# Two-layer transformer trunk: windowed attention, matrix-memory heads, indexed sparse latent attention

A Trainium2 kernel in raw Bass, and a series of changes to it. Each change is traced through the code, then its result is given.

Weights stream from HBM as numbered panels into two `raw` buffers; ScalarE writes a rounded part to `wh`, VectorE or GpSimd writes the remainder to `wl`, and TensorE forms each panel, apart from the four that start at `U0`, in `B[0]` or `B[1]` from three products with the split activations `hh` and `hl`. Loads wait on `lo_done`, `split_hi` on `raw_in` and `mm_done`, `split_lo` on `hi_done`, and `main_panel` on `lo_done` and `evac_done`, so a panel reuses a slot only after the panel two before it has left. The even layer runs eight attention pairs and four memory heads. The odd layer builds a latent, scores keys with eight index heads, keeps the top keys as a mask and runs sixteen heads, with the weight transposes, values and output of one head placed between the tiles of the next head's panels. Every engine has its own in-order program, and counting semaphores such as `h_hi`, `cat_ok`, `p_ok` and `rl_ok` order them.

## The inputs

The reference program's inputs, by name, type and shape:

~~~text
x: float32 [1, 512, 2048]
rel_bias: float32 [32, 16]
norm_even: float32 [1, 2048]
w_in_even: float32 [1, 2048, 6664]
a_q_norm: float32 [1, 64]
a_k_norm: float32 [1, 64]
a_sinks: float32 [1, 16]
b_conv_w: float32 [1, 4, 1024]
b_conv_b: float32 [1, 1024]
b_i_bias: float32 [1, 4]
b_f_bias: float32 [1, 4]
b_out_norm: float32 [1, 1024]
w_out_even: float32 [1, 2048, 2048]
norm_odd: float32 [1, 2048]
w_in_odd: float32 [1, 2048, 5192]
c_kv_norm: float32 [1, 512]
c_w_uk: float32 [1, 512, 128]
c_w_uv: float32 [1, 16, 512, 128]
c_q_norm: float32 [1, 128]
c_k_norm: float32 [1, 128]
w_out_odd: float32 [1, 2048, 2048]
~~~

## The kernel

This version passes the check below. Parts that the changes do not touch are left out, as marked.

~~~python
from contextlib import ExitStack
import numpy as np
import concourse.bass as bass
from concourse import mybir
F32 = mybir.dt.float32
F32R = mybir.dt.float32r
BF16 = mybir.dt.bfloat16
BYTES = {F32: 4, F32R: 4, BF16: 2}
ALU = mybir.AluOpType
ACT = mybir.ActivationFunctionType
AX = mybir.AxisListType.X
P = 128
D = 2048
T = 512
KT = D // P
TT = T // P
EPS = 1e-6
NEG = -1e30
POOL_TILES = range(6, 14)
MIX_ORDER = [0, 6, 1, 7, 2, 8, 3, 9, 4, 10, 5, 11, 12, 13, 14, 15]
LO_BEFORE = [0, KT, 2 * KT - len(POOL_TILES), 3 * KT - len(POOL_TILES)]
UNROLL = 4
TAKEN = -3e38
FUTURE = -1e38
A_DIM, A_PAIRS, A_KV = 64, 8, 4
M_HEADS, M_QK, M_V = 4, 128, 256
C_HEADS, C_DIM, C_LAT, C_IH, C_ID, TOPK = 16, 128, 512, 8, 64, 128
LT = C_LAT // P
K0 = 0
GATES = 4
# ... lines 31 to 33 left out
IKW = E0 + KT
IQ0 = IKW + 1
CKV = IQ0 + 4
# ... lines 37 to 40 left out
NPANEL = F0 + KT
NCOL = 0
def _cols(n):
    global NCOL
    NCOL += n
    return NCOL - n
G_EVEN = _cols(KT)
G_ODD = _cols(KT)
G_AQ = _cols(1)
G_AK = _cols(1)
G_LAT = _cols(LT)
G_CQ = _cols(1)
G_CK = _cols(1)
SINKS = _cols(8 * A_PAIRS)
I_BIAS = _cols(1)
F_BIAS = _cols(1)
M_PAR = _cols(12 * M_HEADS)
IDENT, BLOCK1, ONES, HEAD1, NCONST = 0, 128, 256, 384, 386
NREL = 640
NBUCKET = 32
class Panel:
    def __init__(self, base, j=0, per=0):
        self.n = base + per * j
        self.slot = base % 2
        self.fills = base // 2 + (per // 2) * j + 1
        self.primed = not isinstance(self.n, int) or self.n >= 2
class OwnSteps:
    def __init__(self, eng, sem):
        self.eng, self.sem, self.base, self.k = eng, sem, 0, 0
    def mark(self, ins):
        ins.then_inc(self.sem, 1)
        self.k += 1
    def settle(self):
        self.eng.wait_ge(self.sem, self.base + self.k)
    def link(self, ins):
        self.mark(ins)
        self.settle()
    def enter(self, i, first, per):
        self.start = self.base + self.k
        self.base, self.k, self.per = self.start + (i - first) * per, 0, per
    def leave(self, count):
        assert self.k == self.per, (self.k, self.per)
        self.base, self.k = self.start + count * self.per, 0
# ... lines 84 to 100 left out
EVEN, ODD = Unit(True), Unit(False)
def trunk_program(nc, panels, xT, cols_in, const_src, onehot_in, rel_in, wuk_src, outT):
    x1T = nc.dram_tensor("x1T", (KT, P, T), F32, kind="Internal").ap()
    tab_d = nc.dram_tensor("tab_d", (16, NREL), F32, kind="Internal").ap()
    toep_d = nc.dram_tensor("toep_d", (16, P, T), F32, kind="Internal").ap()
    top = [-(-nc.sbuf_base // 64) * 64]
    def fixed(name, shape, dt=F32):
        size = int(np.prod(shape[1:])) * BYTES[dt]
        t = nc.alloc_sbuf_tensor_at(name, shape, dt, offset=top[0])
        top[0] += -(-size // 32) * 32
        return t
# ... lines 112 to 194 left out
    G = [zm(f"G{i}", [P, T]) for i in range(2)]
    em = zm("em", [P, T])
    E = zm("E", [P, 1280])
# ... lines 198 to 204 left out
    V = zo("V", [P, TT, C_HEADS * C_DIM])
# ... lines 206 to 247 left out
    SC_AT = {1: 0, 2: 256, 3: 640}
    EOFF = [0, 512, 896, 1152]
# ... lines 250 to 253 left out
    def col(c, n=1):
        return cols[:, c:c + n]
    with ExitStack() as ctx:
        B = [ctx.enter_context(nc.psum_tensor(f"B{i}", [P, T], F32)) for i in range(8)]
        def sem(name):
            return ctx.enter_context(nc.semaphore(name))
# ... lines 260 to 283 left out
        def u_of(u, j):
            return j if u.even else A_PAIRS + j
        def pt_of(u, j):
            return 4 * j if u.even else 4 * A_PAIRS + ODD.banks * j
# ... lines 288 to 290 left out
            def load(pn):
                if pn.primed:
                    sp.wait_ge(lo_done, pn.n - 1)
                sp.dma_start(raw[pn.slot][:, :, :].rearrange("p k c -> p (k c)"),
                             panels[bass.ds(pn.n, 1), :, :].rearrange("a p n -> p (a n)")).then_inc(raw_in[pn.slot], 16)
# ... lines 296 to 306 left out
        def _(pool):
# ... lines 308 to 325 left out
            def load_bias_a(j):
                pool.dma_start(bias_a[:, :, :], toep_d[bass.ds(2 * j, 2), :, 256:512].rearrange("a p n -> p a n"))\
                    .then_inc(bias_in, 16)
            def mask_bias_a(unit):
                pool.wait_ge(bias_in, 16 * unit)
                pool.tensor_tensor(bias_a[:, :, :], bias_a[:, :, :], wm[:, :].unsqueeze(1).to_broadcast([P, 2, 256]),
                                   ALU.add).then_inc(bias_ok, 1)
# ... lines 333 to 338 left out
            with pool.Fori(1, M_HEADS + 1) as made:
                pool.wait_ge(cat_ok, A_PAIRS)
                pool.wait_ge(m_E, made)
                for s in range(TT):
# ... lines 343 to 346 left out
            def act_lo2(phase):
                for k in POOL_TILES:
                    pool.wait_ge(h_hi, KT * phase + MIX_ORDER.index(k) + 1)
                    pool.tensor_tensor(hl[:, k, :], xs[:, k, :], hh[:, k, :].bitcast(F32), ALU.subtract)\
                        .then_inc(h_lo2, 1)
            act_lo2(1)
            def load_res(src, m, s):
                pool.dma_start(res[s][:, :], src[bass.ds(m, 1), :, :].rearrange("a p n -> p (a n)"))\
                    .then_inc(res_in[s], 16)
# ... lines 356 to 359 left out
            def even_out(i, last=False):
                for s in range(2):
# ... lines 362 to 369 left out
                    add = pool.tensor_tensor(ssum[:, :], ssum[:, :], ptmp[:, :], ALU.add)
                    add.then_inc(x1_ss, 1) if last and s else own.link(add)
            with pool.Fori(0, KT // 2 - 1) as i:
                own.enter(i, 0, 4)
# ... lines 374 to 379 left out
            def load_bias_c(h):
                for b, t, _, w, _, _, c in ODD.blocks:
                    pool.dma_start(bias_c[:, c:c + w], toep_d[bass.ds(h, 1), :, T - w:T].rearrange("a p n -> p (a n)"))\
                        .then_inc(bias_in, 16)
            def mask_bias_c(h):
                pool.wait_ge(bias_in, 16 * A_PAIRS + 64 * h + 64)
                pool.tensor_tensor(bias_c[:, :], bias_c[:, :], mask_c[:, :], ALU.add).then_inc(bias_ok, 1)
            load_bias_c(0)
            pool.wait_ge(iw_ok, 1)
            t = TT - 1
            dst = sc[:, SC_AT[t]:SC_AT[t] + T]
            for h in range(C_IH):
                pool.wait_ge(rl_ok, C_IH * 2 + h + 1)
                r = rl[h % 4][:, :]
                if h == 0:
                    pool.tensor_scalar(dst, r, iwt[:, t, h:h + 1], None, ALU.mult).then_inc(rl_used3, 1)
                else:
                    own.link(pool.tensor_scalar(r, r, iwt[:, t, h:h + 1], None, ALU.mult))
                    pool.tensor_tensor(dst, dst, r, ALU.add).then_inc(rl_used3, 1)
                pool.wait_ge(rl_used3, h + 1)
            pool.wait_ge(lo_done, U0)
            for n in range(U0, O0 + 3):
                pool.wait_ge(hi_done, n + 1)
                pool.tensor_tensor(wl[n % 2][:, :, :], raw[n % 2][:, :, :], wh[n % 2][:, :, :].bitcast(F32),
                                   ALU.subtract).then_inc(lo_done, 1)
            pool.wait_ge(mask_ok, 1)
            mask_bias_c(0)
            with pool.Fori(1, C_HEADS) as h:
                pool.wait_ge(negm_ok, A_PAIRS + h)
                load_bias_c(h)
                mask_bias_c(h)
            act_lo2(3)
            pool.wait_ge(pv_mm, A_PAIRS + C_HEADS)
            load_res(x1T, 0, 0)
            load_res(x1T, 1, 1)
            def odd_out(i, last=False):
                for s in range(2):
                    m = 2 * i + s
                    pool.wait_ge(evac_done, F0 + m + 1)
                    pool.dma_start(outT[bass.ds(m, 1), :, :].rearrange("a p n -> p (a n)"), yt[s][:, :])\
                        .then_inc(y_out[s], 16)
                    if not last:
                        load_res(x1T, m + 2, s)
# ... lines 423 to 428 left out
        def _(pe):
            def mm(out, lhsT, rhs, start=True, stop=True):
                return nc.tensor.matmul(out, lhsT, rhs, start=start, stop=stop)
            def wait_tile(phase, k):
                if phase in (1, 3) and k in POOL_TILES:
                    pe.wait_ge(h_lo2, len(POOL_TILES) * (phase // 2) + POOL_TILES.index(k) + 1)
                else:
                    mine = k if phase in (0, 2) or k < POOL_TILES[0] else k - len(POOL_TILES)
                    pe.wait_ge(h_lo, LO_BEFORE[phase] + mine + 1)
            def main_panel(pn, conv=None, between=None, tiles=range(KT)):
                if tiles[0] == 0:
                    pe.wait_ge(lo_done, pn.n + 1)
                    if pn.primed:
                        pe.wait_ge(evac_done, pn.n - 1)
                acc, w1, w2 = B[pn.slot], wh[pn.slot], wl[pn.slot]
                for k in tiles:
                    if between and k in between:
                        between[k]()
                    if conv is not None:
                        wait_tile(conv, k)
                    mm(acc[:, :], w1[:, k, :], hh[:, k, :], k == 0, False)
                    mm(acc[:, :], w1[:, k, :], hl[:, k, :], False, False)
                    last = mm(acc[:, :], w2[:, k, :], hh[:, k, :], False, k == KT - 1)
                if tiles[-1] == KT - 1:
                    last.then_inc(mm_done, 1)
            def transpose4(bank, src, rows_=P):
                for t in range(TT):
                    last = nc.tensor.transpose(bank[:, t * P:t * P + rows_], src[:, t * P:(t + 1) * P],
                                               ident[0:rows_, 0:rows_])
                return last
            def logits(u, j):
                sq = sq_a if u.even else sq_c
                pe.wait_ge(sq_ok, u_of(u, j) + 1)
                for t in range(TT):
                    w = 2 if u.even else 1
                    last = mm(B[6][:, w * t:w * t + w], sq[:, t * P:(t + 1) * P],
                              head1 if u.even else ones[:, 0:1])
                last.then_inc(qss_mm, 1)
                if u.even:
                    pe.wait_ge(q_lo, j + 1)
                for b, t, h, w, bank, c, _ in u.blocks:
                    dst = B[bank][:, c:c + w]
                    tok = slice(t * P, (t + 1) * P)
                    if u.even:
                        keys = bass.ds((j // 2) * T + (t + 1) * P - w, w)
                        mm(dst, qst[:, h, tok], kh[:, :, :].rearrange("p g n -> p (g n)")[:, keys], True, False)
                        last = mm(dst, qst[:, h, tok], kl[:, :, :].rearrange("p g n -> p (g n)")[:, keys], False, True)
                    else:
                        last = mm(dst, q_c[:, tok], kk[:, 0:w])
                last.then_inc(lg_mm, 1)
            def transpose_weights(u, j):
                S = S_a if u.even else S_c
                pe.wait_ge(p_ok, u_of(u, j) + 1)
                n = len(u.pv)
                for i, (b, s, _) in enumerate(u.pv):
                    last = nc.tensor.transpose(B[2 + i // 4][:, (i % 4) * P:(i % 4 + 1) * P], S[:, s:s + P], ident)
                    if i % 4 == 3 or i == n - 1:
                        last.then_inc(pt_mm, 1)
            def weighted_values(u, j):
                PT, n = PT_a if u.even else PT_c, len(u.pv)
                for i, (b, _, vt) in enumerate(u.pv):
                    if i % 4 == 0:
                        pe.wait_ge(pt_ok, pt_of(u, j) + i // 4 + 1)
                    if u.even:
                        rhs = vA[:, vt, bass.ds((j // 2) * A_DIM, A_DIM)]
                    else:
                        rhs = V[:, vt, bass.ds(j * C_DIM, C_DIM)]
                    last = mm(B[6][:, b * u.ow:(b + 1) * u.ow], PT[:, i * P:(i + 1) * P], rhs,
                              i == 0 or u.pv[i - 1][0] != b, i == n - 1 or u.pv[i + 1][0] != b)
                last.then_inc(pv_mm, 1)
            def rest_of_unit(u, j):
                return {0: lambda: transpose_weights(u, j), 6: lambda: weighted_values(u, j),
                        12: lambda: outputs(u, j)}
            def outputs(u, j):
                pe.wait_ge(os_ok, u_of(u, j) + 1)
                transpose4(B[7], os_a if u.even else os_c).then_inc(oT_mm, 1)
            def bias_table():
                pe.wait_ge(tab_in, 32)
                mm(B[2][0:16, 0:512], rel_sb[:, :], once[:, 0:512])
                mm(B[3][0:16, 0:NREL - 512], rel_sb[:, :], once[:, 512:NREL]).then_inc(tab_mm, 1)
# ... lines 509 to 523 left out
                mm(B[2 + p][:, :], block1, ksq[p][:, :]).then_inc(kss_mm, 1)
            pe.wait_ge(evac_done, 3)
            transpose4(B[4], vf[0]).then_inc(vT_mm, 1)
            main_panel(Panel(4))
            pe.wait_ge(evac_done, 4)
            transpose4(B[5], vf[1]).then_inc(vT_mm, 1)
            def gate_columns():
                pe.wait_ge(gate_a, 1)
                for t in range(TT):
                    last = nc.tensor.transpose(B[7][:, 4 * t:4 * t + 4], ga[:, t * P:(t + 1) * P], ident[0:4, 0:4])
                last.then_inc(acol_mm, 1)
            main_panel(Panel(5))
            main_panel(Panel(6), between={8: gate_columns})
            pe.wait_ge(kd_ok, 2)
            pe.wait_ge(vA_ok, 2)
            logits(EVEN, 0)
            def unit(u, base, j):
                main_panel(Panel(base, j, 2))
                main_panel(Panel(base + 1, j, 2), between=rest_of_unit(u, j - 1))
                logits(u, j)
            pe.wait_ge(acol_ok, 1)
            with pe.Fori(1, A_PAIRS) as j:
                unit(EVEN, A0, j)
            def head(h, first=False):
                pn = [Panel(M0 + u, h, 8) for u in range(8)]
                main_panel(pn[0])
                main_panel(pn[1], between=rest_of_unit(EVEN, A_PAIRS - 1) if first else None)
                main_panel(pn[2])
                pe.wait_ge(m_par, h + 1)
# ... lines 553 to 561 left out
                if first:
                    pe.wait_ge(cat_ok, A_PAIRS)
                pe.wait_ge(evac_done, pn[2].n + 1)
                transpose4(B[7], mvf[0]).then_inc(m_vT, 1)
# ... lines 566 to 606 left out
            main_panel(Panel(IKW + 4))
            done = 0
            def index_scores(t, half):
                nonlocal done
                pe.wait_ge(iq_lo, 5)
                w = P * (t + 1)
                for h in range(4 * half, 4 * half + 4):
                    if done >= 4:
                        pe.wait_ge(rl_ok, done - 3)
                    dst, tok = B[2 + done % 4][:, 0:w], slice(t * P, (t + 1) * P)
                    mm(dst, iqst[:, h, tok], ikh[:, 0:w], True, False)
                    mm(dst, iqst[:, h, tok], ikl[:, 0:w], False, True).then_inc(isc_mm, 1)
                    done += 1
            for c in range(3):
                main_panel(Panel(CKV + c), between={5: lambda: index_scores(c + 1, 0),
                                                    11: lambda: index_scores(c + 1, 1)})
            main_panel(Panel(CKV + 3))
            pe.wait_ge(lsq_ok, LT)
            for c in range(LT):
                last = mm(B[6][:, :], ones, latsq[:, c, :], c == 0, c == LT - 1)
            last.then_inc(lss_mm, 1)
            main_panel(Panel(Q0))
            pe.wait_ge(wuk_in, 16)
            pe.wait_ge(lat_ok, LT)
            for c in range(LT):
                last = mm(B[6][:, :], wuk[:, c, :], latf[:, c, :], c == 0, c == LT - 1)
            last.then_inc(ck_mm, 1)
            for g in range(4):
                pn = Panel(U0 + g)
                pe.wait_ge(lo_done, pn.n + 1)
                if g == 0:
                    pe.wait_ge(latl_ok, LT)
                    pe.wait_ge(evac_done, U0)
                    pe.wait_ge(rl_ok, 3 * C_IH)
                if g == 1:
                    pe.wait_ge(cksq_ok, 1)
# ... lines 643 to 647 left out
                for t in range(TT):
# ... lines 649 to 652 left out
                    for c in range(LT):
                        mm(dst, lath[:, c, tok], w1[:, c, :], c == 0, False)
                        mm(dst, lath[:, c, tok], w2[:, c, :], False, False)
                        last = mm(dst, latl[:, c, tok], w1[:, c, :], False, c == LT - 1)
                last.then_inc(mm_done, 1)
            main_panel(Panel(O0 + 1))
            pe.wait_ge(evac_done, O0 + 1)
            pe.wait_ge(kk_ok, 1)
            logits(ODD, 0)
            with pe.Fori(1, C_HEADS) as j:
                unit(ODD, O0, j)
            main_panel(Panel(F0), conv=3, tiles=MIX_ORDER[:-1])
            main_panel(Panel(F0 + 1), tiles=range(KT - 1), between={
                0: lambda: transpose_weights(ODD, C_HEADS - 1), 4: lambda: weighted_values(ODD, C_HEADS - 1),
                8: lambda: outputs(ODD, C_HEADS - 1), 13: lambda: main_panel(Panel(F0), conv=3, tiles=[KT - 1])})
            main_panel(Panel(F0 + 1), tiles=[KT - 1])
            with pe.Fori(1, KT // 2) as i:
                main_panel(Panel(F0, i, 2))
                main_panel(Panel(F0 + 1, i, 2))
        @block.scalar
        def _(act):
            own = OwnSteps(act, act_own)
            A = nc.scalar.activation
            def split_hi(pn):
                act.wait_ge(raw_in[pn.slot], 16 * pn.fills)
                if pn.primed:
                    act.wait_ge(mm_done, pn.n - 1)
                A(wh[pn.slot][:, :, :], raw[pn.slot][:, :, :], ACT.Copy).then_inc(hi_done, 1)
            def act_hi(k, gain=None):
                A(hh[:, k, :], xs[:, k, :], ACT.Copy, scale=col(gain + k) if gain is not None else 1.0)\
                    .then_inc(h_hi, 1)
            def after_q(u, j, first=False, lookahead=True):
                pn = Panel(A0 if u.even else O0, j, 2)
                act.wait_ge(mm_done, pn.n + 1)
                if not first:
                    move_blocks(u, j - 1)
                split_hi(Panel((A0 if u.even else O0) + 2, j, 2))
                act.wait_ge(evac_done, pn.n + 1)
                if u.even:
                    for h in range(2):
                        r = slice(64 * h, 64 * h + 64)
                        ins = A(qst[r, h, :], qf[r, :], ACT.Copy)
                    ins.then_inc(q_hi, 1)
                    A(sq_a[:, :], qf[:, :], ACT.Square).then_inc(sq_ok, 1)
                else:
                    act.wait_ge(pv_mm, u_of(u, j))
                    A(sq_c, q_c[:, :], ACT.Square).then_inc(sq_ok, 1)
            def move_blocks(u, j):
                PT = PT_a if u.even else PT_c
                for i in range(u.banks):
                    act.wait_ge(pt_mm, pt_of(u, j) + i + 1)
                    w = min(T, P * len(u.pv) - i * T)
                    A(PT[:, i * T:i * T + w], B[2 + i][:, 0:w], ACT.Copy).then_inc(pt_ok, 1)
            def after_z(u, j, last=False):
                base = (A0 if u.even else O0) + 1
                S, zf, th = (S_a, zf_a, th_a) if u.even else (S_c, zf_c, th_c)
                n = 8 if u.even else 4
                act.wait_ge(qss_mm, u_of(u, j) + 1)
                A(rtq[:, 0:n], B[6][:, 0:n], ACT.Sqrt, bias=epsc[:, :], scale=u.inv_dim).then_inc(rtq_ok, 1)
                if not last:
                    split_hi(Panel(base + 2, j, 2))
                else:
                    for i, k in enumerate(MIX_ORDER[:12]):
                        act.wait_ge(cat_ok, A_PAIRS + k + 1)
                        act_hi(k)
                        if i == 5:
                            split_hi(Panel(F0 + 1))
                act.wait_ge(evac_done, Panel(base, j, 2).n + 1)
                A(th[:, :], zf[:, :], ACT.Tanh, scale=0.5).then_inc(th_ok, 1)
                act.wait_ge(negm_ok, u_of(u, j) + 1)
                for b, t, h, w, _, _, s in u.blocks:
                    ins = A(S[:, s:s + w], S[:, s:s + w], ACT.Exp, bias=negm[:, b:b + 1],
                            accum_out=sums[:, b:b + 1])
                if u.even:
                    act.wait_ge(sk_ok, j + 1)
                    ins = A(esink[:, :], sink_arg[:, :], ACT.Exp)
                ins.then_inc(p_ok, 1)
            act.wait_ge(cols_ok, 16)
            for c in range(4):
                if c == 0:
                    split_hi(Panel(0))
                act.wait_ge(x_in[c], 16)
                for k in range(4 * c, 4 * c + 4):
                    act_hi(k, G_EVEN)
                if c == 2:
                    split_hi(Panel(1))
            A(sqx[:, :, :], xs[:, 8:12, :], ACT.Square).then_inc(x_sq, 1)
            act.wait_ge(x_sqp, 1)
            A(sq4[:, :, :], xs[:, 12:16, :], ACT.Square).then_inc(x_sq, 1)
            act.wait_ge(ss_mm, 1)
            act.wait_ge(setup, 1)
            A(krt[:, :], B[7][:, :], ACT.Sqrt, bias=epsc[:, :], scale=1.0 / D).then_inc(ss_rt, 1)
            act.wait_ge(tab_mm, 1)
            A(tab[:, 0:512], B[2][0:16, :], ACT.Copy)
            A(tab[:, 512:NREL], B[3][0:16, 0:NREL - 512], ACT.Copy).then_inc(tab_sb, 1)
            for p in range(2):
                split_hi(Panel(2 + p))
                act.wait_ge(evac_done, p + 1)
                A(ksq[p][:, :], kf[p][:, :], ACT.Square).then_inc(ksq_ok, 1)
            for p in range(2):
                split_hi(Panel(4 + p))
                act.wait_ge(kss_mm, p + 1)
                if p:
                    act.wait_ge(kd_ok, 1)
                A(krt[:, :], B[2 + p][:, :], ACT.Sqrt, bias=epsc[:, :], scale=1.0 / A_DIM).then_inc(krt_ok, 1)
                act.wait_ge(vT_mm, p + 1)
                A(vA[:, :, p * P:(p + 1) * P], B[4 + p][:, :].rearrange("p (t d) -> p t d", t=TT),
                  ACT.Copy).then_inc(vA_ok, 1)
                act.wait_ge(kn_ok, p + 1)
                for a in range(2):
# ... lines 763 to 772 left out
            A(acol[:, :].rearrange("p (h t) -> p t h", t=TT), B[7][:, 0:16].rearrange("p (t h) -> p t h", t=TT),
              ACT.Copy).then_inc(acol_ok, 1)
            after_z(EVEN, 0)
            with act.Fori(1, A_PAIRS) as j:
                after_q(EVEN, j)
                after_z(EVEN, j)
            def head(h, first=False, last=False):
                pn = [Panel(M0 + u, h, 8) for u in range(10)]
                def ahead(u):
                    act.wait_ge(mm_done, pn[u].n + 1)
                    split_hi(pn[u + 2])
                for u in range(2):
# ... lines 785 to 787 left out
                    act.wait_ge(m_conv, 2 * h + u + 1)
                    A(cth[:, :], cy[:, :], ACT.Tanh, scale=0.5).then_inc(m_cth, 1)
                ahead(2)
                act.wait_ge(m_bc, h + 1)
                A(em[:, :], B[6][:, :], ACT.Exp, scale=-1.0).then_inc(m_em, 1)
                act.wait_ge(m_T, h + 1)
                for s in range(TT):
# ... lines 795 to 797 left out
                for v in range(2):
                    ahead(3 + v)
                    if v:
                        act.wait_ge(evac_done, pn[4].n + 1)
                        A(tho[0][:, :], ogf[:, :], ACT.Tanh, scale=0.5).then_inc(m_gth, 1)
                    act.wait_ge(m_vT, 2 * h + v + 1)
                    A(vtm[:, :, v * P:(v + 1) * P], B[7][:, :].rearrange("p (t d) -> p t d", t=TT),
                      ACT.Copy).then_inc(m_vA, 1)
                ahead(5)
                act.wait_ge(evac_done, pn[5].n + 1)
                A(tho[1][:, :], ogf[:, :], ACT.Tanh, scale=0.5).then_inc(m_gth, 1)
                act.wait_ge(m_h, h + 1)
                for v in range(2):
# ... lines 811 to 813 left out
                act.wait_ge(evac_done, pn[6].n + 1)
                A(m_th[:, :], ogf[:, :], ACT.Tanh, scale=0.5).then_inc(m_gth, 1)
                act.wait_ge(m_ss, h + 1)
                A(em[:, :], B[5][:, :], ACT.Sqrt, bias=epsc[:, :], scale=1.0 / M_V).then_inc(m_rtk, 1)
                if not last:
                    ahead(7)
                else:
                    act.wait_ge(mm_done, E0)
                    for k in MIX_ORDER[:KT - 2]:
# ... lines 823 to 825 left out
                        if k == 7:
                            act.wait_ge(evac_done, pn[7].n + 1)
                            A(m_th[:, :], ogf[:, :], ACT.Tanh, scale=0.5).then_inc(m_gth, 1)
                    return
                act.wait_ge(evac_done, pn[7].n + 1)
                A(m_th[:, :], ogf[:, :], ACT.Tanh, scale=0.5).then_inc(m_gth, 1)
            head(0, first=True)
            with act.Fori(1, M_HEADS - 1) as h:
# ... lines 834 to 849 left out
            def ahead(n):
                act.wait_ge(mm_done, n + 1)
                split_hi(Panel(n + 2))
            act.wait_ge(ss_mm, 2)
            A(rt_tmp[:, :], B[7][:, :], ACT.Sqrt, bias=epsc[:, :], scale=1.0 / D).then_inc(ss_rt, 1)
            def index_hi(n):
                act.wait_ge(evac_done, n + 1)
# ... lines 857 to 867 left out
            A(iwt[:, :, :].rearrange("p t h -> p (t h)"), B[7][:, 0:TT * C_IH], ACT.Copy,
              scale=float(C_IH) ** -0.5).then_inc(iw_ok, 1)
            for n in range(IKW + 3, CKV):
                ahead(n)
                index_hi(n)
            done = 0
            def relu_scores(t):
                nonlocal done
                for h in range(C_IH):
                    act.wait_ge(isc_mm, done + 1)
                    if done >= 2 * C_IH + 4:
                        act.wait_ge(rl_used3, h - 3)
                    elif done >= 4:
                        act.wait_ge(rl_used, done - 3)
                    A(rl[done % 4][:, 0:P * (t + 1)], B[2 + done % 4][:, 0:P * (t + 1)], ACT.Relu,
                      scale=float(C_ID) ** -0.5).then_inc(rl_ok, 1)
                    done += 1
            relu_scores(1)
            for c in range(LT):
                ahead(CKV + c)
                act.wait_ge(evac_done, CKV + c + 1)
                A(latsq[:, c, :], latf[:, c, :], ACT.Square).then_inc(lsq_ok, 1)
                if c < 2:
                    relu_scores(c + 2)
            act.wait_ge(lss_mm, 1)
            A(latr[:, :], B[6][:, :], ACT.Sqrt, bias=epsc[:, :], scale=1.0 / C_LAT).then_inc(lrt_ok, 1)
            for c in range(LT):
                act.wait_ge(lat_ok, c + 1)
                A(lath[:, c, :], latf[:, c, :], ACT.Copy).then_inc(lath_ok, 1)
            act.wait_ge(ck_mm, 1)
            A(kfc[:, :], B[6][:, :], ACT.Copy)
# ... lines 899 to 902 left out
            for g in range(4):
                if g == 1:
                    act.wait_ge(ckss_mm, 1)
                    A(krc[:, :], B[7][:, :], ACT.Sqrt, bias=epsc[:, :], scale=1.0 / C_DIM).then_inc(ckrt_ok, 1)
                ahead(U0 + g)
                if g == 0:
                    act.wait_ge(rl_used3, C_IH)
                for t in range(TT):
                    ins = A(V[:, t, g * T:(g + 1) * T], B[4 * (g % 2) + t][:, :], ACT.Copy)
                ins.then_inc(evac_done, 1)
            after_z(ODD, 0)
            with act.Fori(1, C_HEADS - 1) as j:
                after_q(ODD, j)
                after_z(ODD, j)
            after_q(ODD, C_HEADS - 1)
            after_z(ODD, C_HEADS - 1, last=True)
            for k in MIX_ORDER[12:KT - 1]:
                act.wait_ge(cat_ok, A_PAIRS + k + 1)
                act_hi(k)
            move_blocks(ODD, C_HEADS - 1)
            act.wait_ge(cat_ok, A_PAIRS + KT)
            act_hi(KT - 1)
            with act.Fori(0, KT // 2 - 1) as i:
                for s in range(2):
                    act.wait_ge(mm_done, F0 + 2 * i + s + 1)
                    split_hi(Panel(F0 + 2 + s, i, 2))
        @block.vector
        def _(dve):
            own = OwnSteps(dve, dve_own)
            V_ = nc.vector
            def split_lo(pn):
                dve.wait_ge(hi_done, pn.n + 1)
                V_.tensor_tensor(wl[pn.slot][:, :, :], raw[pn.slot][:, :, :], wh[pn.slot][:, :, :].bitcast(F32),
                                 ALU.subtract).then_inc(lo_done, 1)
            def evac(pn, out, rows_=slice(0, P), out_rows=None):
                dve.wait_ge(mm_done, pn.n + 1)
                return V_.tensor_tensor(out, B[pn.slot][rows_, :], rstd[rows_, :], ALU.mult)
            def act_lo(k, phase, gain=None):
                if phase in (1, 3) and k in POOL_TILES:
                    return
                dve.wait_ge(h_hi, KT * phase + (MIX_ORDER.index(k) if phase in (1, 3) else k) + 1)
                hi = hh[:, k, :].bitcast(F32)
                if gain is None:
                    ins = V_.tensor_tensor(hl[:, k, :], xs[:, k, :], hi, ALU.subtract)
                else:
                    ins = V_.scalar_tensor_tensor(hl[:, k, :], xs[:, k, :], col(gain + k), hi, ALU.mult, ALU.subtract)
                ins.then_inc(h_lo, 1)
            def after_q(u, j, first=False):
                base = A0 if u.even else O0
                pn = Panel(base, j, 2)
                if u.even:
                    evac(pn, qf[:, :]).then_inc(evac_done, 1)
                else:
                    evac(pn, q_c[:, :]).then_inc(evac_done, 1)
                split_lo(Panel(base + 2, j, 2))
                if u.even:
                    dve.wait_ge(q_hi, j + 1)
                    for h in range(2):
                        r, o = slice(64 * h, 64 * h + 64), slice(64 - 64 * h, 128 - 64 * h)
                        ins = V_.tensor_tensor(qst[o, h, :], qf[r, :], qst[r, h, :].bitcast(F32), ALU.subtract)
                    ins.then_inc(q_lo, 1)
                if not first:
                    normalise(u, j - 1)
            def normalise(u, j):
# ... lines 967 to 974 left out
                V_.tensor_tensor(OS[:, :].rearrange("p (b d) -> p b d", b=n),
                                 B[6][:, :].rearrange("p (b d) -> p b d", b=n),
                                 rinv[:, 0:n].unsqueeze(2).to_broadcast([P, n, u.ow]), ALU.mult).then_inc(os_ok, 1)
            def gate_out(u, j):
                dve.wait_ge(oT_mm, u_of(u, j) + 1)
                V_.scalar_tensor_tensor(xs[:, bass.ds(j, 1), :].rearrange("p a n -> p (a n)"), B[7][:, :], 0.5,
                                        (zf_a if u.even else zf_c)[:, :], ALU.mult, ALU.mult).then_inc(cat_ok, 1)
            def after_z(u, j, first=False, last=False):
                base = (A0 if u.even else O0) + 1
                S, th = (S_a, th_a) if u.even else (S_c, th_c)
                zf = zf_a if u.even else zf_c
                n = u.nb
                if not first:
                    gate_out(u, j - 1)
                    dve.wait_ge(cat_ok, u_of(u, j))
                evac(Panel(base, j, 2), zf[:, :]).then_inc(evac_done, 1)
                if last:
                    for k in range(POOL_TILES[0]):
                        act_lo(k, 3)
                        if k == 2:
                            split_lo(Panel(F0 + 1))
                dve.wait_ge(rtq_ok, u_of(u, j) + 1)
                own.link(V_.reciprocal(rq[:, 0:n], rtq[:, 0:n]))
                dve.wait_ge(lg_mm, u_of(u, j) + 1)
                dve.wait_ge(bias_ok, u_of(u, j) + 1)
                for b, t, h, w, bank, c, s in u.blocks:
                    own.mark(V_.scalar_tensor_tensor(S[:, s:s + w], B[bank][:, c:c + w], rq[:, b:b + 1],
                                                     bias_a[:, h, 256 - w:256] if u.even else bias_c[:, s:s + w],
                                                     ALU.mult, ALU.add))
                own.settle()
                if u.even:
                    by_block = S[:, :].rearrange("p (b n) -> p b n", b=n)
                    own.mark(V_.tensor_reduce(negm[:, 0:2], by_block[:, 0:2, 0:P], AX, ALU.max, negate=True))
                    own.link(V_.tensor_reduce(negm[:, 2:8], by_block[:, 2:8, :], AX, ALU.max, negate=True))
                    ns = nsink[:, bass.ds(8 * j, 8)]
                    V_.tensor_tensor(negm[:, :], negm[:, :], ns, ALU.min).then_inc(negm_ok, 1)
                    dve.wait_ge(negm_ok, j + 1)
                    V_.tensor_tensor(sink_arg[:, :], negm[:, :], ns, ALU.subtract).then_inc(sk_ok, 1)
                else:
                    for b, t, h, w, bank, c, s in u.blocks:
                        ins = V_.tensor_reduce(negm[:, b:b + 1], S[:, s:s + w], AX, ALU.max, negate=True)
                    ins.then_inc(negm_ok, 1)
                if not last:
                    split_lo(Panel(base + 2, j, 2))
                dve.wait_ge(th_ok, u_of(u, j) + 1)
                own.link(V_.scalar_tensor_tensor(zf[:, :], th[:, :], 1.0, zf[:, :], ALU.add, ALU.mult))
            dve.wait_ge(cols_ok, 16)
            own.mark(V_.scalar_tensor_tensor(kgain[:, 0:1], col(G_AQ), float(A_DIM) ** -0.5, col(G_AK),
                                             ALU.mult, ALU.mult))
            own.mark(V_.scalar_tensor_tensor(kgain[:, 1:2], col(G_CQ), float(C_DIM) ** -0.5, col(G_CK),
                                             ALU.mult, ALU.mult))
            own.link(V_.tensor_scalar(nsink[:, :], col(SINKS, 8 * A_PAIRS), -1.0, None, ALU.mult))
            split_lo(Panel(0))
            for k in range(KT):
                act_lo(k, 0, G_EVEN)
                if k == 11:
                    split_lo(Panel(1))
            dve.wait_ge(x_sqp, 1)
            for c, sq in enumerate((sqx, sq4)):
                dve.wait_ge(x_sq, c + 1)
                V_.tensor_tensor(ss4[:, :, :], ss4[:, :, :], sq[:, :, :], ALU.add).then_inc(x_ss, 1)
                dve.wait_ge(x_ss, c + 1)
            dve.wait_ge(ss_rt, 1)
            own.link(V_.reciprocal(rstd[:, :], krt[:, :]))
            for p in range(2):
                evac(Panel(p), kf[p][:, :]).then_inc(evac_done, 1)
                split_lo(Panel(2 + p))
            for p in range(2):
                evac(Panel(2 + p), vf[p][:, :]).then_inc(evac_done, 1)
                split_lo(Panel(4 + p))
                dve.wait_ge(krt_ok, p + 1)
                own.link(V_.reciprocal(kn[:, :], krt[:, :]))
                V_.scalar_tensor_tensor(kn[:, :], kf[p][:, :], kgain[:, 0:1], kn[:, :], ALU.mult, ALU.mult)\
                    .then_inc(kn_ok, 1)
                dve.wait_ge(kh_ok, p + 1)
                for a in range(2):
                    r, g = slice(64 * a, 64 * a + 64), 2 * p + a
                    for b in range(2):
                        last = V_.tensor_tensor(kl[64 * b:64 * b + 64, g, :], kn[r, :], kh[r, g, :].bitcast(F32),
# ... lines 1054 to 1062 left out
            own.mark(V_.tensor_scalar(gi[:, :], gi[:, :], cols[0:4, I_BIAS:I_BIAS + 1], None, ALU.add))
            V_.tensor_scalar(gf[:, :], gf[:, :], cols[0:4, F_BIAS:F_BIAS + 1], None, ALU.add).then_inc(gate_f, 1)
            dve.wait_ge(gate_f, 1)
            dve.wait_ge(gate_u, 1)
# ... lines 1067 to 1081 left out
            def head(h, first=False, last=False):
# ... lines 1083 to 1086 left out
                own.mark(V_.tensor_copy(acur[:, :], acol[:, bass.ds(TT * h, TT)]))
                V_.tensor_copy(selcur[:, :], const[0:4, bass.ds(IDENT + h, 1)].to_broadcast([4, P])).then_inc(m_par, 1)
                if first:
                    own.mark(V_.memset(cx[:, 0:3], 0.0))
                own.settle()
                for u, dst in ((0, qs), (1, ks)):
# ... lines 1093 to 1103 left out
                    dve.wait_ge(m_cth, 2 * h + u + 1)
                    V_.scalar_tensor_tensor(dst[:, :], cth[:, :], 1.0, cy[:, :], ALU.add, ALU.mult).then_inc(m_qk, 1)
                    if first and u == 0:
                        normalise(EVEN, A_PAIRS - 1)
# ... lines 1108 to 1137 left out
                for v in range(2):
# ... lines 1139 to 1156 left out
                    V_.scalar_tensor_tensor(xs[:, bass.ds(A_PAIRS + 2 * h + v, 1), :].rearrange("p a n -> p (a n)"),
                                            hn[v][:, :], 0.25, G[v][:, :], ALU.mult, ALU.mult).then_inc(m_cat, 1)
            head(0, first=True)
            with dve.Fori(1, M_HEADS - 1) as h:
# ... lines 1161 to 1201 left out
            def add_scores(t):
                w, at = P * (t + 1), SC_AT[t]
                dst = sc[:, at:at + w]
                for h in range(C_IH):
                    done = C_IH * (t - 1) + h
                    dve.wait_ge(rl_ok, done + 1)
                    src = rl[done % 4][:, 0:w]
                    if h == 0:
                        V_.tensor_scalar(dst, src, iwt[:, t, h:h + 1], None, ALU.mult).then_inc(rl_used, 1)
                    else:
                        V_.scalar_tensor_tensor(dst, src, iwt[:, t, h:h + 1], dst, ALU.mult, ALU.add)\
                            .then_inc(rl_used, 1)
                    dve.wait_ge(rl_used, done + 1)
            def take(t, rounds):
                w, at = P * (t + 1), SC_AT[t]
# ... lines 1217 to 1219 left out
                with dve.Fori(bodies + 1, bodies + 1 + rounds // UNROLL) as n:
                    for r in range(UNROLL):
                        if r:
                            dve.wait_ge(*scored[t])
                            dve.wait_ge(taken8[r - 1], n)
                        V_.max(v8[:, :], dst).then_inc(found8[r], 1)
                        dve.wait_ge(*scored[t])
                        dve.wait_ge(found8[r], n)
                        V_.match_replace(dst, v8[:, :], dst, TAKEN).then_inc(taken8[r], 1)
                    dve.wait_ge(taken8[UNROLL - 1], n)
                bodies += rounds // UNROLL
            bodies = 0
            scored = {1: (rl_used, C_IH), 2: (rl_used, 2 * C_IH), 3: (rl_used3, C_IH)}
            def hide_future(t):
                end = SC_AT[t] + P * (t + 1)
                dve.wait_ge(*scored[t])
                own.link(V_.memset(sc[0:64, end - 64:end], FUTURE))
            def make_mask(t):
                w, at = P * (t + 1), SC_AT[t]
                c = ODD.blocks[t][6]
                return V_.tensor_scalar(mask_c[:, c:c + w], sc[:, at:at + w], TAKEN * 0.9, NEG, ALU.is_gt, ALU.mult)
# ... lines 1241 to 1245 left out
            for c in range(LT):
                evac(Panel(CKV + c), latf[:, c, :]).then_inc(evac_done, 1)
                if c < 3:
                    split_lo(Panel(CKV + c + 2))
# ... lines 1250 to 1306 left out
EVEN_STEPS = 2 + 1 + 8 + 2 + 1
ODD_STEPS = 1 + 1 + 4 + 1
HEAD_STEPS = 2 + 2 * 3 + 2 * 2 + 4 + 1 + 2
# ... lines 1310 to 1316 left out
def kernel(**inputs):
# ... lines 1318 to 1321 left out
    def columns(w, c, n=P):
        return w[:, c:c + n].reshape(KT, P, n).transpose(1, 0, 2)
    we, wo = a["w_in_even"][0], a["w_in_odd"][0]
    panels = np.zeros((NPANEL, P, KT * P), f32)
    def put(n, block):
        panels[n].reshape(P, KT, P)[:, :, :block.shape[2]] = block
# ... lines 1328 to 1389 left out
    t = {k: nc.dram_tensor(k, v.shape, F32, kind="ExternalInput").ap() for k, v in arrays.items()}
    outT = nc.dram_tensor("outT", (KT, P, T), F32, kind="ExternalOutput").ap()
# ... lines 1392 to 1397 left out
~~~

## The check

Each version is built for the chip and then run in the instruction-level simulator with its race detector on. The run must end, and the outputs must be finite and agree with the reference within bounds. A version can fail by a data race (a PSUM bank conflict among them), a semaphore race, a deadlock, NaN or inf, wrong values, a read of memory that it has not written, or a refusal by the build. The simulator fills memory that was never written with NaN and refuses most reads of bytes that still belong to an earlier tile.

## Change 1, to the kernel above

~~~diff
--- before.py
+++ after.py
@@ -391,10 +391,14 @@
             for h in range(C_IH):
                 pool.wait_ge(rl_ok, C_IH * 2 + h + 1)
                 r = rl[h % 4][:, :]
+                if h % 2 == 0:
+                    weight = iwt[:, t, h:h + 1].to_broadcast([P, T])
+                    ins = pool.tensor_tensor(r if h else dst, r, weight, ALU.mult)
                 if h == 0:
-                    pool.tensor_scalar(dst, r, iwt[:, t, h:h + 1], None, ALU.mult).then_inc(rl_used3, 1)
+                    ins.then_inc(rl_used3, 1)
                 else:
-                    own.link(pool.tensor_scalar(r, r, iwt[:, t, h:h + 1], None, ALU.mult))
+                    if h % 2 == 0:
+                        own.link(ins)
                     pool.tensor_tensor(dst, dst, r, ALU.add).then_inc(rl_used3, 1)
                 pool.wait_ge(rl_used3, h + 1)
             pool.wait_ge(lo_done, U0)
@@ -533,7 +537,7 @@
                     last = nc.tensor.transpose(B[7][:, 4 * t:4 * t + 4], ga[:, t * P:(t + 1) * P], ident[0:4, 0:4])
                 last.then_inc(acol_mm, 1)
             main_panel(Panel(5))
-            main_panel(Panel(6), between={8: gate_columns})
+            main_panel(Panel(6), between={13: gate_columns})
             pe.wait_ge(kd_ok, 2)
             pe.wait_ge(vA_ok, 2)
             logits(EVEN, 0)
@@ -618,8 +622,8 @@
                     mm(dst, iqst[:, h, tok], ikl[:, 0:w], False, True).then_inc(isc_mm, 1)
                     done += 1
             for c in range(3):
-                main_panel(Panel(CKV + c), between={5: lambda: index_scores(c + 1, 0),
-                                                    11: lambda: index_scores(c + 1, 1)})
+                main_panel(Panel(CKV + c), between={7: lambda: index_scores(c + 1, 0),
+                                                    13: lambda: index_scores(c + 1, 1)})
             main_panel(Panel(CKV + 3))
             pe.wait_ge(lsq_ok, LT)
             for c in range(LT):
@@ -663,8 +667,8 @@
                 unit(ODD, O0, j)
             main_panel(Panel(F0), conv=3, tiles=MIX_ORDER[:-1])
             main_panel(Panel(F0 + 1), tiles=range(KT - 1), between={
-                0: lambda: transpose_weights(ODD, C_HEADS - 1), 4: lambda: weighted_values(ODD, C_HEADS - 1),
-                8: lambda: outputs(ODD, C_HEADS - 1), 13: lambda: main_panel(Panel(F0), conv=3, tiles=[KT - 1])})
+                1: lambda: transpose_weights(ODD, C_HEADS - 1), 5: lambda: weighted_values(ODD, C_HEADS - 1),
+                9: lambda: outputs(ODD, C_HEADS - 1), 13: lambda: main_panel(Panel(F0), conv=3, tiles=[KT - 1])})
             main_panel(Panel(F0 + 1), tiles=[KT - 1])
             with pe.Fori(1, KT // 2) as i:
                 main_panel(Panel(F0, i, 2))
@@ -712,10 +716,10 @@
                 if not last:
                     split_hi(Panel(base + 2, j, 2))
                 else:
-                    for i, k in enumerate(MIX_ORDER[:12]):
+                    for i, k in enumerate(MIX_ORDER[:KT - 1]):
                         act.wait_ge(cat_ok, A_PAIRS + k + 1)
                         act_hi(k)
-                        if i == 5:
+                        if i == 9:
                             split_hi(Panel(F0 + 1))
                 act.wait_ge(evac_done, Panel(base, j, 2).n + 1)
                 A(th[:, :], zf[:, :], ACT.Tanh, scale=0.5).then_inc(th_ok, 1)
@@ -739,6 +743,7 @@
             A(sqx[:, :, :], xs[:, 8:12, :], ACT.Square).then_inc(x_sq, 1)
             act.wait_ge(x_sqp, 1)
             A(sq4[:, :, :], xs[:, 12:16, :], ACT.Square).then_inc(x_sq, 1)
+            split_hi(Panel(2))
             act.wait_ge(ss_mm, 1)
             act.wait_ge(setup, 1)
             A(krt[:, :], B[7][:, :], ACT.Sqrt, bias=epsc[:, :], scale=1.0 / D).then_inc(ss_rt, 1)
@@ -746,7 +751,8 @@
             A(tab[:, 0:512], B[2][0:16, :], ACT.Copy)
             A(tab[:, 512:NREL], B[3][0:16, 0:NREL - 512], ACT.Copy).then_inc(tab_sb, 1)
             for p in range(2):
-                split_hi(Panel(2 + p))
+                if p:
+                    split_hi(Panel(3))
                 act.wait_ge(evac_done, p + 1)
                 A(ksq[p][:, :], kf[p][:, :], ACT.Square).then_inc(ksq_ok, 1)
             for p in range(2):
@@ -879,8 +885,12 @@
                         act.wait_ge(rl_used3, h - 3)
                     elif done >= 4:
                         act.wait_ge(rl_used, done - 3)
-                    A(rl[done % 4][:, 0:P * (t + 1)], B[2 + done % 4][:, 0:P * (t + 1)], ACT.Relu,
-                      scale=float(C_ID) ** -0.5).then_inc(rl_ok, 1)
+                    relu = A(rl[done % 4][:, 0:P * (t + 1)], B[2 + done % 4][:, 0:P * (t + 1)], ACT.Relu,
+                             scale=float(C_ID) ** -0.5)
+                    if t == 3 and h % 2:
+                        own.link(relu)
+                        relu = A(rl[done % 4][:, :], rl[done % 4][:, :], ACT.Copy, scale=iwt[:, t, h:h + 1])
+                    relu.then_inc(rl_ok, 1)
                     done += 1
             relu_scores(1)
             for c in range(LT):
@@ -916,9 +926,6 @@
                 after_z(ODD, j)
             after_q(ODD, C_HEADS - 1)
             after_z(ODD, C_HEADS - 1, last=True)
-            for k in MIX_ORDER[12:KT - 1]:
-                act.wait_ge(cat_ok, A_PAIRS + k + 1)
-                act_hi(k)
             move_blocks(ODD, C_HEADS - 1)
             act.wait_ge(cat_ok, A_PAIRS + KT)
             act_hi(KT - 1)
@@ -991,8 +998,7 @@
                 if last:
                     for k in range(POOL_TILES[0]):
                         act_lo(k, 3)
-                        if k == 2:
-                            split_lo(Panel(F0 + 1))
+                    split_lo(Panel(F0 + 1))
                 dve.wait_ge(rtq_ok, u_of(u, j) + 1)
                 own.link(V_.reciprocal(rq[:, 0:n], rtq[:, 0:n]))
                 dve.wait_ge(lg_mm, u_of(u, j) + 1)
@@ -1034,11 +1040,12 @@
                 dve.wait_ge(x_sq, c + 1)
                 V_.tensor_tensor(ss4[:, :, :], ss4[:, :, :], sq[:, :, :], ALU.add).then_inc(x_ss, 1)
                 dve.wait_ge(x_ss, c + 1)
+            split_lo(Panel(2))
             dve.wait_ge(ss_rt, 1)
             own.link(V_.reciprocal(rstd[:, :], krt[:, :]))
             for p in range(2):
                 evac(Panel(p), kf[p][:, :]).then_inc(evac_done, 1)
-                split_lo(Panel(2 + p))
+            split_lo(Panel(3))
             for p in range(2):
                 evac(Panel(2 + p), vf[p][:, :]).then_inc(evac_done, 1)
                 split_lo(Panel(4 + p))
~~~

The change moves odd-head weighting of the t == 3 scores to ScalarE, advances both splits of Panel(2), and shifts several between points and the late conversions and splits. Two things are to be checked: whether each odd rl buffer is weighted by iwt exactly once before rl_ok releases it, and whether the early split_hi and split_lo of Panel(2) wait on nothing queued behind them.

`relu_scores(3)` runs h = 0 to 7. For odd h, `own.link(relu)` waits for the Relu's write before the in-place `ACT.Copy` with `scale=iwt[:, t, h:h + 1]`, and only that Copy carries `rl_ok`. GpSimd waits for `rl_ok` at 17 + h, multiplies by `weight` for h = 0, 2, 4 and 6, and adds odd buffers as they stand. Each of the eight heads' scores is weighted exactly once.

`split_hi(Panel(2))` waits for `raw_in[0]` at 32 and `mm_done` at 1. The load needs `lo_done` at 1, from `split_lo(Panel(0))`, which VectorE issues ahead of its sixteen `act_lo` calls. `Panel(0)` is not primed, so its matmuls wait for no `evac_done`, and all sixteen `act_hi` calls stand before the split. VectorE's `split_lo(Panel(2))` needs `hi_done` at 3 and, ahead of it, `x_sq` at 2; both come from ScalarE instructions in front of the wait on `ss_mm`. `split_hi(Panel(3))` stands behind `evac_done` at 1, and both `evac` calls precede `split_lo(Panel(3))`. In the last odd unit the fifteen conversions ask for `cat_ok` up to 23, which VectorE has waited for ahead of its `if last:` block, and `split_hi(Panel(F0 + 1))` needs `mm_done` and `lo_done` at F0, not the later `split_lo`. Each moved `between` point stays inside its panel, behind the entry waits and ahead of tile 15.

Verdict: it passes the check.

Result: the version passed the check.

## Change 2, on top of change 1

~~~diff
--- before.py
+++ after.py
@@ -537,7 +537,7 @@
                     last = nc.tensor.transpose(B[7][:, 4 * t:4 * t + 4], ga[:, t * P:(t + 1) * P], ident[0:4, 0:4])
                 last.then_inc(acol_mm, 1)
             main_panel(Panel(5))
-            main_panel(Panel(6), between={13: gate_columns})
+            main_panel(Panel(6), between={8: gate_columns})
             pe.wait_ge(kd_ok, 2)
             pe.wait_ge(vA_ok, 2)
             logits(EVEN, 0)
@@ -716,10 +716,10 @@
                 if not last:
                     split_hi(Panel(base + 2, j, 2))
                 else:
-                    for i, k in enumerate(MIX_ORDER[:KT - 1]):
+                    for i, k in enumerate(MIX_ORDER[:12]):
                         act.wait_ge(cat_ok, A_PAIRS + k + 1)
                         act_hi(k)
-                        if i == 9:
+                        if i == 5:
                             split_hi(Panel(F0 + 1))
                 act.wait_ge(evac_done, Panel(base, j, 2).n + 1)
                 A(th[:, :], zf[:, :], ACT.Tanh, scale=0.5).then_inc(th_ok, 1)
@@ -926,6 +926,9 @@
                 after_z(ODD, j)
             after_q(ODD, C_HEADS - 1)
             after_z(ODD, C_HEADS - 1, last=True)
+            for k in MIX_ORDER[12:KT - 1]:
+                act.wait_ge(cat_ok, A_PAIRS + k + 1)
+                act_hi(k)
             move_blocks(ODD, C_HEADS - 1)
             act.wait_ge(cat_ok, A_PAIRS + KT)
             act_hi(KT - 1)
@@ -1040,12 +1043,11 @@
                 dve.wait_ge(x_sq, c + 1)
                 V_.tensor_tensor(ss4[:, :, :], ss4[:, :, :], sq[:, :, :], ALU.add).then_inc(x_ss, 1)
                 dve.wait_ge(x_ss, c + 1)
-            split_lo(Panel(2))
             dve.wait_ge(ss_rt, 1)
             own.link(V_.reciprocal(rstd[:, :], krt[:, :]))
             for p in range(2):
                 evac(Panel(p), kf[p][:, :]).then_inc(evac_done, 1)
-            split_lo(Panel(3))
+                split_lo(Panel(2 + p))
             for p in range(2):
                 evac(Panel(2 + p), vf[p][:, :]).then_inc(evac_done, 1)
                 split_lo(Panel(4 + p))
~~~

The change restores the gate_columns point, the ScalarE order of the last odd unit, and the split_lo calls inside the evac loop, keeping split_hi(Panel(2)) early. Two things are to be checked: whether the waits on hi_done and evac_done for Panels 2 and 3 form no cycle, and whether h_hi reaches every count the six act_lo calls need before split_lo(Panel(F0 + 1)).

ScalarE issues `split_hi(Panel(2))` before its wait on `ss_mm`, so `hi_done` gets to 3 ahead of any wait on `evac_done`. VectorE runs `evac(Panel(0), ...)`, making `evac_done` 1, then `split_lo(Panel(2))`, then `evac(Panel(1), ...)`, making it 2, then `split_lo(Panel(3))`, which wants `hi_done` at 4. `split_hi(Panel(3))` at p = 1 stands behind the wait for `evac_done` 1 only; the wait for 2 follows it. Its `mm_done` at 2 needs Panels 0 and 1, which are not primed and wait for no evacuation. No cycle forms.

`h_hi` enters the last unit at 48. Tiles 0 to 5 lie at positions 0, 2, 4, 6, 8 and 10 of `MIX_ORDER`, so `act_lo` wants 49 up to 59. ScalarE converts twelve tiles, reaching 60, with `split_hi(Panel(F0 + 1))` after the sixth. That split waits for its load and for `mm_done` at F0; the load needs `lo_done` at F0, which does not count Panel F0 + 1. The conversions ask for `cat_ok` up to 20, and VectorE has already waited for 23.

Verdict: it passes the check.

Result: the version passed the check.

## Change 3, on top of change 1

~~~diff
--- before.py
+++ after.py
@@ -998,7 +998,8 @@
                 if last:
                     for k in range(POOL_TILES[0]):
                         act_lo(k, 3)
-                    split_lo(Panel(F0 + 1))
+                        if k == 2:
+                            split_lo(Panel(F0 + 1))
                 dve.wait_ge(rtq_ok, u_of(u, j) + 1)
                 own.link(V_.reciprocal(rq[:, 0:n], rtq[:, 0:n]))
                 dve.wait_ge(lg_mm, u_of(u, j) + 1)
@@ -1040,12 +1041,11 @@
                 dve.wait_ge(x_sq, c + 1)
                 V_.tensor_tensor(ss4[:, :, :], ss4[:, :, :], sq[:, :, :], ALU.add).then_inc(x_ss, 1)
                 dve.wait_ge(x_ss, c + 1)
-            split_lo(Panel(2))
             dve.wait_ge(ss_rt, 1)
             own.link(V_.reciprocal(rstd[:, :], krt[:, :]))
             for p in range(2):
                 evac(Panel(p), kf[p][:, :]).then_inc(evac_done, 1)
-            split_lo(Panel(3))
+                split_lo(Panel(2 + p))
             for p in range(2):
                 evac(Panel(2 + p), vf[p][:, :]).then_inc(evac_done, 1)
                 split_lo(Panel(4 + p))
~~~

The change puts split_lo(Panel(F0 + 1)) back after the third act_lo, and the splits of Panels 2 and 3 back inside the evac loop, on VectorE alone. Two things are to be checked: whether ScalarE reaches split_hi(Panel(F0 + 1)) at i == 9 without needing later VectorE work, and whether the hi_done and evac_done waits around Panels 2 and 3 form no cycle.

VectorE reaches the `if last:` block after `gate_out(ODD, 14)`, a wait for `cat_ok` at 23, and the `evac` of the z panel. ScalarE's first ten conversions cover tiles 0 to 4 and 6 to 10 and ask for `cat_ok` up to 19. At i == 9, `split_hi(Panel(F0 + 1))` waits for `mm_done` at F0 and for its load, which needs `lo_done` at F0; VectorE's `after_z(ODD, 14)` issued the `split_lo` that brings it there. ScalarE has passed `qss_mm` at 24, whose matmuls stand behind the z panel, and the Trainium skill ("TensorE: Matmul & The Clock Gate") says matmuls complete in program order. So VectorE may stop in `split_lo(Panel(F0 + 1))` after `act_lo(2, 3)`, and ScalarE still supplies `hi_done`.

Around Panels 2 and 3, `split_hi(Panel(2))` precedes every ScalarE wait on `evac_done`, giving `hi_done` 3. VectorE issues evac 0, split 2, evac 1, split 3. ScalarE needs `evac_done` 1 before `split_hi(Panel(3))` and 2 only after it, while VectorE asks for `hi_done` 4 after both evacuations. Every wait points to work issued ahead of the other engine's wait.

Verdict: it passes the check.

Result: the version passed the check.

## Change 4, on top of change 1

~~~diff
--- before.py
+++ after.py
@@ -622,8 +622,8 @@
                     mm(dst, iqst[:, h, tok], ikl[:, 0:w], False, True).then_inc(isc_mm, 1)
                     done += 1
             for c in range(3):
-                main_panel(Panel(CKV + c), between={7: lambda: index_scores(c + 1, 0),
-                                                    13: lambda: index_scores(c + 1, 1)})
+                main_panel(Panel(CKV + c), between={5: lambda: index_scores(c + 1, 0),
+                                                    11: lambda: index_scores(c + 1, 1)})
             main_panel(Panel(CKV + 3))
             pe.wait_ge(lsq_ok, LT)
             for c in range(LT):
@@ -667,8 +667,8 @@
                 unit(ODD, O0, j)
             main_panel(Panel(F0), conv=3, tiles=MIX_ORDER[:-1])
             main_panel(Panel(F0 + 1), tiles=range(KT - 1), between={
-                1: lambda: transpose_weights(ODD, C_HEADS - 1), 5: lambda: weighted_values(ODD, C_HEADS - 1),
-                9: lambda: outputs(ODD, C_HEADS - 1), 13: lambda: main_panel(Panel(F0), conv=3, tiles=[KT - 1])})
+                0: lambda: transpose_weights(ODD, C_HEADS - 1), 4: lambda: weighted_values(ODD, C_HEADS - 1),
+                8: lambda: outputs(ODD, C_HEADS - 1), 13: lambda: main_panel(Panel(F0), conv=3, tiles=[KT - 1])})
             main_panel(Panel(F0 + 1), tiles=[KT - 1])
             with pe.Fori(1, KT // 2) as i:
                 main_panel(Panel(F0, i, 2))
~~~

The change issues index_scores two tiles earlier within its panels, and the last odd unit's three steps one tile earlier within Panel(F0 + 1). Two things are to be checked: whether rl_ok still guards every reuse of B[2] to B[5] by index_scores without a circular wait, and whether p_ok, pt_ok and os_ok can be reached while the last tile of Panel(F0) is outstanding.

`index_scores` writes `B[2 + done % 4]`, and `main_panel` writes only `B[0]` or `B[1]`. Score `done` waits for `rl_ok` at `done - 3`, which counts the Relu of score `done - 4`, or the Copy behind it, and that Relu is the last reader of that bank. That Relu needs `isc_mm` at `done - 3`, a matmul TensorE issued one half earlier. Apart from its `between` steps, a panel without `conv` waits only at its entry, and it increments `mm_done` only at tile 15. Halves at tiles 5 and 11 therefore stay behind the entry waits and ahead of `mm_done`, so no ScalarE wait on `mm_done` moves across a score it needs.

In `Panel(F0 + 1)` the steps stand at 0, 4 and 8, behind the entry waits, and the last tile of Panel F0 stands at 13. `p_ok` follows ScalarE's fifteen conversions, which need `cat_ok` up to 23 and not tile 15. `move_blocks(ODD, C_HEADS - 1)` gives `pt_ok` ahead of `act.wait_ge(cat_ok, A_PAIRS + KT)`. `normalise` turns the values in `B[6]` into `os_ok`; `outputs` then gives `oT_mm`, and `gate_out` the 24th `cat_ok`. The chain ends in tile 15 and never starts from it.

Verdict: it passes the check.

Result: the version passed the check.

## Change 5, to the kernel above

~~~diff
--- before.py
+++ after.py
@@ -391,10 +391,14 @@
             for h in range(C_IH):
                 pool.wait_ge(rl_ok, C_IH * 2 + h + 1)
                 r = rl[h % 4][:, :]
+                if h % 2 == 0:
+                    weight = iwt[:, t, h:h + 1].to_broadcast([P, T])
+                    ins = pool.tensor_tensor(r if h else dst, r, weight, ALU.mult)
                 if h == 0:
-                    pool.tensor_scalar(dst, r, iwt[:, t, h:h + 1], None, ALU.mult).then_inc(rl_used3, 1)
+                    ins.then_inc(rl_used3, 1)
                 else:
-                    own.link(pool.tensor_scalar(r, r, iwt[:, t, h:h + 1], None, ALU.mult))
+                    if h % 2 == 0:
+                        own.link(ins)
                     pool.tensor_tensor(dst, dst, r, ALU.add).then_inc(rl_used3, 1)
                 pool.wait_ge(rl_used3, h + 1)
             pool.wait_ge(lo_done, U0)
~~~

The change makes GpSimd multiply by iwt with a broadcast tensor_tensor for even heads only, and add r directly for odd heads. Two things are to be checked: whether every odd head's rl buffer already carries its iwt weight when GpSimd adds it to dst, and whether each even product is complete before the add that reads r.

ScalarE writes each `rl` buffer with one instruction, `ACT.Relu` with the constant `scale=float(C_ID) ** -0.5`, and that instruction carries `rl_ok`. `iwt` does not appear in it. `scored` names `rl_used3` for t = 3, so the sum in `sc` for that block is the one GpSimd builds here. Its only multiplications by `iwt` now sit under `if h % 2 == 0:`. For h = 1, 3, 5 and 7 the code goes straight to `pool.tensor_tensor(dst, dst, r, ALU.add)`, so four of the eight heads enter with weight 1.

For even heads, h = 0 writes its product to `dst` and the loop waits for `rl_used3` at 1. For h = 2, 4 and 6, `own.link(ins)` increments and waits before the add reads `r`. These products are complete and correct, and no wait is broken.

The sum is therefore wrong for tokens 384 to 511. `take` marks the largest of them with `TAKEN`, `make_mask(3)` compares the block with `TAKEN * 0.9`, and `mask_bias_c` adds the mask to the bias of every odd head. Those tokens attend to the wrong keys, and their outputs are wrong.

Verdict: it gives wrong values.

Result: the version gave wrong values.

~~~text
output 0 (1, 512, 2048): relative error 4.715e-01 (under 2e-2 is asked for); farthest at (0, 402, 1251): -139.61239624023438 for 22.66130256652832
~~~
